# A change to a kernel

A Trainium2 kernel in Tile. Each change is traced through the code before it is run; then its result is given, and at the end why.

## The inputs

From the reference program:

~~~python
D_MODEL = 1024
BATCH = 1
SEQ = 1024
DEPTH = 2
DEC_BATCH = 8
DEC_SEQ = 1
PAST_LEN = 2048
PAGE_SIZE = 128
HEAD_DIM = 64
DILATED_GROUPS = ((128, 1), (512, 4), (2048, 16))
N_DIL = len(DILATED_GROUPS)
HEADS_PER_GROUP = 4
ATT_QKV = N_DIL * HEADS_PER_GROUP * HEAD_DIM
ATT_OUT = HEADS_PER_GROUP * HEAD_DIM
CONV_DIM = D_MODEL - ATT_OUT
CONV_WIDTH = 31
D_IN = 3 * ATT_QKV + 2 * CONV_DIM
D_FF = 4 * D_MODEL
ROT_DIM = HEAD_DIM // 4
ROPE_THETA = 500000.0
BLK = 128
ATT_SCALE = HEAD_DIM ** -0.5
RMS_EPS = 1e-6
LN_EPS = 1e-5
NEG_INF = -1e30
kernel_name = "hybrid_dilated_attn_conformer_decoder_step"
_drawn_inputs = setup_inputs
def setup_inputs(seed: int = 0) -> dict:
    key = jax.random.key(seed)
    ks = jax.random.split(key, 20)
    f32 = jnp.float32
    def nrm(k, shape, scale):
        return jax.random.normal(k, shape, f32) * scale
    def kv_shape(w):
        return (DEPTH, DEC_BATCH, 2, min(w, PAST_LEN), HEADS_PER_GROUP, HEAD_DIM)
    return {
        "x_prompt": nrm(ks[0], (BATCH, SEQ, D_MODEL), 1.0),
        "x_sample": nrm(ks[1], (DEC_BATCH, DEC_SEQ, D_MODEL), 1.0),
        "cache_kv_w128": nrm(ks[2], kv_shape(DILATED_GROUPS[0][0]), 1.0),
        "cache_kv_w512": nrm(ks[3], kv_shape(DILATED_GROUPS[1][0]), 1.0),
        "cache_kv_w2048": nrm(ks[4], kv_shape(DILATED_GROUPS[2][0]), 1.0),
        "state_conv": nrm(ks[5], (DEPTH, DEC_BATCH, CONV_WIDTH - 1, CONV_DIM), 0.5),
        "w_in": nrm(ks[6], (DEPTH, D_MODEL, D_IN), D_MODEL ** -0.5),
        "w_o": nrm(ks[7], (DEPTH, D_MODEL, D_MODEL), D_MODEL ** -0.5),
        "conv_w": nrm(ks[8], (DEPTH, CONV_WIDTH, CONV_DIM), CONV_WIDTH ** -0.5),
        "conv_b": nrm(ks[9], (DEPTH, CONV_DIM), 0.02),
        "conv_ln_g": 1.0 + nrm(ks[10], (DEPTH, CONV_DIM), 0.02),
        "conv_ln_b": nrm(ks[11], (DEPTH, CONV_DIM), 0.02),
        "norm_mix": 1.0 + nrm(ks[12], (DEPTH, D_MODEL), 0.02),
        "norm_ffn": 1.0 + nrm(ks[13], (DEPTH, D_MODEL), 0.02),
        "w_up": nrm(ks[14], (DEPTH, D_MODEL, D_FF), D_MODEL ** -0.5),
        "w_down": nrm(ks[15], (DEPTH, D_FF, D_MODEL), D_FF ** -0.5),
        "norm_final": 1.0 + nrm(ks[16], (D_MODEL,), 0.02),
    }
def setup_inputs(seed=0):
    import zlib
    import numpy as np
    out = dict(_drawn_inputs(seed))
    spreads = {}
    factors = {'conv_ln_g': 3.756, 'conv_ln_b': 4.519, 'norm_final': 8.102, 'norm_ffn': 4.282}
    for name, (base, spread) in spreads.items():
        noise = np.random.default_rng([zlib.crc32(name.encode()), seed]).standard_normal(out[name].shape)
        drawn = base * np.exp(spread * noise) if base else spread * noise
        out[name] = jnp.asarray(drawn.astype(out[name].dtype))
    for name, factor in factors.items():
        out[name] = (out[name] * factor).astype(out[name].dtype)
    return out
~~~

## The kernel

This version passes the check below. Parts that the changes do not touch are left out, as marked.

~~~python
from contextlib import ExitStack, contextmanager, nullcontext
import concourse.bass as bass
import concourse.tile as tile
from concourse import mybir
from concourse._compat import with_exitstack
F32 = mybir.dt.float32
F32R = mybir.dt.float32r
AF = mybir.ActivationFunctionType
ALU = mybir.AluOpType
AX = mybir.AxisListType
PSUM = bass.MemoryType.PSUM
DRAM = bass.MemoryType.DRAM
P = 128
D = 1024
KD = D // P
SEQ = 1024
NB = 8
TOK = SEQ + NB
DEPTH = 2
HD = 64
GROUPS = ((128, 1), (512, 4), (2048, 16))
CD = 768
NCT = CD // P
# ... lines 24 to 26 left out
ASCALE = HD ** -0.5
BANKS = {'mm': 2, 'sc': 2, 'tr': 2, 'pv': 1, 'ln': 1}
# ... lines 29 to 33 left out
NORM_LATER = 0
QCHUNKS = ((0, 512), (512, 256), (768, 264))
CHUNKS = ((0, 384), (384, 384), (768, 264))
NORM_ROUNDS = tuple((c,) for c in CHUNKS)
LN_ROUNDS = (CHUNKS,)
TH = TOK // 2
TQ = TH // 2
HALVES = ((0, TH), (TH, TH))
QUARTERS = tuple((TQ * i, TQ) for i in range(4))
PRODUCTS = (("a12", "b21"), ("a11", "b11"), ("s2", "t2"), ("s1", "t1"), ("s3", "t3"), ("s4", "b22"), ("a22", "t4"))
LAST = (("a11", "b11"), ("s2", "t2"), ("s1", "t1"), ("s3", "t3"), ("s4", "b22"), ("a22", "t4"), ("a12", "b21"))
GROUP_SOON = 420
# ... lines 46 to 51 stand in the diff
    if u[0] == "g":
        return (2304 + P * u[1], 3072 + P * u[1])
    if u[0] == "v":
        return (1536 + 256 * u[1], 1664 + 256 * u[1])
    return (256 * u[1] + P * u[2], 768 + 256 * u[1] + P * u[2])
NPIECE = len(UNITS) * 4 + 16 + (DFF // FCH) * 16
@with_exitstack
def tile_hybrid_decoder_step(
    ctx: ExitStack,
    tc: tile.TileContext,
    xT: bass.AP,
    caches,
# ... lines 64 to 78 left out
):
    nc = tc.nc
    const = ctx.enter_context(tc.tile_pool(name="const", bufs=1))
    wp = ctx.enter_context(tc.tile_pool(name="wp", bufs=1))
    xs = ctx.enter_context(tc.tile_pool(name="xs", bufs=1))
    tp = ctx.enter_context(tc.tile_pool(name="tp", bufs=1))
    dp = ctx.enter_context(tc.tile_pool(name="dp", bufs=1, space=DRAM))
    state = {"piece": 0, "next": 0, "bank": 0, "norm": 1, "lent": []}
    def open_banks(name):
        state["scope"] = ExitStack()
        state["ps"] = state["scope"].enter_context(tc.tile_pool(name=name, bufs=1, space=PSUM, reuse_waits="tile"))
        for tag in ("sc", "mm", "tr", "pv", "ln"):
            bank(tag, f"first_{tag}{name}")
    def ps_mm(name):
        if state["lent"]:
            return bank(state["lent"].pop(0), name)
        return bank("mm", name)
    def bank(tag, name):
        return state["ps"].tile([P, 512], F32, tag=tag, name=name, bufs=BANKS[tag])
    open_banks("ps0")
    banks = ("mm", "sc", "tr", "mm", "sc", "tr", "pv")
    def ps_any(name):
        state["bank"] += 1
        return bank(banks[state["bank"] % 7], name)
    def ps_x(name):
        return bank("ln", name)
    def ps_n(name):
        state["norm"] += 1
        return bank(("ln", "tr")[state["norm"] % 2], name)
    def ps_s(name):
        return state["ps"].tile([P, 2, 256], F32, tag="sc", name=name, bufs=2)
    def ps_t(name):
        return state["ps"].tile([P, 4, P], F32, tag="tr", name=name, bufs=2)
    def ps_o(name):
        return state["ps"].tile([P, 4, P], F32, tag="pv", name=name, bufs=1)
    NC_L = 34
    prm = const.tile([P, DEPTH * NC_L + 8], F32, name="prm")
# ... lines 116 to 126 left out
    spread = const.tile([P, 4, P], F32, name="spread")
    nc.gpsimd.memset(spread, 0.0)
    for q in range(4):
        nc.gpsimd.memset(spread[32 * q:32 * q + 32, q, :], 1.0 / 32)
    copies = []
    @contextmanager
    def later(off):
        tc.cur_priority += off
        yield
        tc.cur_priority -= off
# ... lines 137 to 142 left out
        raw = pool.tile([P, 2, 256], F32, tag=tag, name=f"raw{i}", bufs=bufs)
# ... lines 144 to 150 left out
        hi = wp.tile([P, 2, 256], F32R, tag="whi", name=f"whi{name}", bufs=5)
# ... lines 152 to 161 left out
    def ws_job(out, pieces, f, xh, xl, lo, n):
        nk = 2 * len(pieces)
        for k in range(nk):
            wh, wl = pieces[k // 2]
# ... lines 166 to 170 left out
    for l in range(DEPTH):
        for b in range(NB):
            for kv in range(2):
                for g, (win, _) in enumerate(GROUPS):
# ... lines 175 to 177 left out
                    parts = max(1, win // 512)
# ... lines 179 to 185 left out
    class InOrder:
        def __init__(self):
            self.last = None
        def __call__(self, emit):
            with tc.issue_after(self.last.ins) if self.last else nullcontext():
                self.last = emit()
# ... lines 192 to 194 left out
    def big(name, dt=F32):
        return tp.tile([P, TOK], dt, tag="big", name=name, bufs=3)
    def act(k, name):
        return tp.tile([P, TOK], F32, tag="act", name=name, bufs=NCT) if k < NCT else big(name)
    def spare(name):
        return tp.tile([P, TOK], F32, tag="out", name=name, bufs=2)
    def norm_split(xk, gcol, nm, by_chunks=False):
        xh, xl, acc = [], [], None
# ... lines 203 to 212 left out
                acc = tp.tile([P, TOK], F32, tag="acc", name=f"acc{nm}", bufs=1)
# ... lines 214 to 226 left out
    def rstd_from(acc, n, eps, nm, tmp, rounds, bank_of=ps_x, more=()):
        r = tmp(f"rq{nm}")
        parts = (acc, *more)
# ... lines 230 to 252 left out
    def quarter_sums(p, sq, first=True, last=True):
        m = TH // 4
        for q in range(4):
            state["sum"] = nc.tensor.matmul(p[32 * q:32 * q + 32, 0:m], ones[:, 0:32], sq[:, m * q:m * q + m], start=first, stop=last,
                                            tile_position=(0, 32 * q), skip_group_check=True)
    def rstd_sums(acc, a, nm, p, more=()):
        parts = (acc[:, a:a + TH], *more)
# ... lines 260 to 275 left out
                state["sum"] = nc.tensor.matmul(b[:, m * q:m * q + m], spread[:, 2 * c + q, :], y, start=True, stop=True)
# ... lines 277 to 283 left out
    def layer(l, x_dram, xin, last):
        nm = f"L{l}"
        xh, xl, rstd, norm_rest = xin
        with ExitStack() as pa:
            ap_ = pa.enter_context(tc.tile_pool(name=f"A{l}", bufs=1, reuse_waits="tile"))
# ... lines 289 to 315 left out
            srow = ap_.tile([P, 3, 32], F32, tag="srow", name=f"srow{nm}")
# ... lines 317 to 438 left out
            def spread_q(p, zq):
                for b0 in range(0, NB, 4):
                    kc = ap_.tile([P, 4, P], F32, tag="kvc", name=f"kq{nm}_{p}{b0}", bufs=2)
# ... lines 442 to 445 left out
                    qb = ps_x(f"qb{nm}_{p}{b0}")
# ... lines 447 to 451 left out
            def qk_unit(g, p, pieces):
# ... lines 453 to 468 left out
                nc.vector.tensor_reduce(snew[:, 2 * p:2 * p + 2, g], prod.rearrange("p (h d) -> p h d", d=HD),
                                        axis=AX.X, op=ALU.add)
                kT = ap_.tile([P, 8, P], F32, tag="kT", name=f"kT{nm}_{g}{p}", bufs=2)
                qT = []
                for half in range(2):
# ... lines 474 to 493 left out
                    nc.scalar.activation(q, tq, AF.Copy, scale=-ASCALE)
# ... lines 495 to 497 left out
            def attend(g, p, qT, kT):
                if g not in stat:
                    stat[g] = ap_.tile([P, 8, 8], F32, tag="stat", name=f"stat{nm}_{g}", bufs=2)
                o_t = spare(f"O{nm}_{g}{p}")
                O = o_t[:, 0:SEQ]
                for half in range(2):
                    po = ps_o(f"po{nm}_{g}{p}{half}")
                    for n0 in range(4 * half, 4 * half + 4, 2):
                        tiles = []
                        sh = [ps_s(f"s{nm}_{g}{p}{n0}{h}") for h in range(2)]
                        for i in range(2):
# ... lines 509 to 511 left out
                            for h in range(2):
                                hs = slice(HD * h, HD * h + HD)
# ... lines 514 to 516 left out
                        for i, (n, blocks, w) in enumerate(tiles):
# ... lines 518 to 520 left out
                            for h in range(2):
                                c = 2 * p + h
                                nc.vector.tensor_tensor_reduce(
                                    out=sm[:, h, :w], in0=sh[h][:, i, :w], in1=mk, scale=1.0, scalar=3.0e38,
                                    op0=ALU.add, op1=ALU.min, accum_out=stat[g][:, n, c:c + 1])
                                nc.scalar.activation(sm[:, h, :w], sm[:, h, :w], AF.Exp, bias=stat[g][:, n, c:c + 1], scale=-1.0,
                                                     accum_out=stat[g][:, n, 4 + c:5 + c])
                        for sm, (n, blocks, w) in zip(sms, tiles):
# ... lines 529 to 535 left out
                            for h in range(2):
                                for b in range(nbk):
                                    v = vt[g][blocks[b]]
                                    nc.tensor.matmul(po[HD * h:HD * h + HD, n - 4 * half, :],
                                                     v[:, P * p + HD * h:P * p + HD * h + HD],
# ... lines 541 to 558 left out
                    for n in range(8):
                        if g == 1:
                            nc.gpsimd.dma_start(sd.rearrange("(b i q) s -> q b i s", b=2, q=4)[n // 2, n % 2],
                                                stat[g][:, n, :])
                        else:
                            nc.gpsimd.dma_start(sd.rearrange("(c r) s -> r c s", r=16)[2 * n:2 * n + 2], stat[g][:, n, :])
                    nc.gpsimd.dma_start(mst[:, g - 1], sd.rearrange("(n p) s -> p n s", p=P))
            def sample_scores(g):
                dil = GROUPS[g][1]
                for b in range(0, NB, 2):
                    kc = ap_.tile([P, 2, 256], F32, tag="kvc", name=f"kc{nm}_{g}{b}", bufs=2)
                    qb = ap_.tile([P, 2, 256], F32, tag="kvc", name=f"qb{nm}_{g}{b}", bufs=2)
# ... lines 571 to 579 stand in the diff
                for g in range(3):
                    nc.tensor.transpose(pt[:32, g, :], srow[:, g, :], ident)
                sT = ap_.tile([32, 3, P], F32, tag="sm", name=f"sTs{nm}", bufs=2)
                nc.vector.tensor_copy(sT, pt[:32, 0:3, :])
                pn = ps_t(f"pm{nm}")
                nc.tensor.matmul(pn[:32, 0, 0:12], sel_t, snew.rearrange("p h g -> p (h g)"), start=True, stop=True)
                dg = ap_.tile([32, 3, 4], F32, tag="dg", name=f"dm{nm}")
                nc.vector.tensor_tensor(dg, pn[:32, 0, 0:12].rearrange("p (h g) -> p g h", g=3),
                                        sel[:, NB:].unsqueeze(1).to_broadcast([32, 3, 4]), op=ALU.mult)
                sn = ap_.tile([32, 3], F32, tag="sn", name=f"sn{nm}")
                nc.vector.tensor_reduce(sn, dg, axis=AX.X, op=ALU.add)
                sm = ap_.tile([32, 8], F32, tag="ssm", name=f"ssm{nm}")
                nc.vector.tensor_reduce(sm[:, 0:1], sT.rearrange("p g k -> p (g k)"), axis=AX.X, op=ALU.max)
                nc.vector.tensor_reduce(sm[:, 1:2], sn, axis=AX.X, op=ALU.max)
                nc.vector.tensor_scalar(sm[:, 2:3], sm[:, 0:1], sm[:, 1:2], -ASCALE, op0=ALU.max, op1=ALU.mult)
                nc.scalar.activation(sT, sT, AF.Exp, bias=sm[:, 2:3], scale=ASCALE, accum_out=sm[:, 3:4])
                nc.scalar.activation(sn, sn, AF.Exp, bias=sm[:, 2:3], scale=ASCALE, accum_out=sm[:, 4:5])
                nc.vector.tensor_tensor(sm[:, 5:6], sm[:, 3:4], sm[:, 4:5], op=ALU.add)
                nc.vector.reciprocal(sm[:, 6:7], sm[:, 5:6])
                nc.vector.tensor_scalar(sT, sT, sm[:, 6:7], None, op0=ALU.mult)
                nc.vector.tensor_scalar(sn, sn, sm[:, 6:7], None, op0=ALU.mult)
# ... lines 601 to 606 left out
                nc.vector.tensor_tensor(dg, sn.unsqueeze(1).to_broadcast([32, 4, 3]),
                                        sel[:, NB:].unsqueeze(2).to_broadcast([32, 4, 3]), op=ALU.mult)
# ... lines 609 to 613 left out
            def sample_values(pk_s, pn_s):
                vacc = []
                for g in range(3):
                    for i in range(2):
# ... lines 618 to 626 left out
                        nc.vector.tensor_tensor(v3, v3, pk_s[:, g, 16 * i:16 * i + 16].unsqueeze(2).to_broadcast([P, 16, HD]),
                                                op=ALU.mult)
# ... lines 629 to 631 left out
                for g in range(3):
                    vn = ap_.tile([NB, 4, HD], F32, tag="kvc", name=f"vnew{nm}_{g}", bufs=2)
                    nc.gpsimd.dma_start(vn.rearrange("p h d -> p (h d)"), vdram[g])
                    nc.vector.tensor_tensor(vn, vn, pn_s[:, :, g:g + 1].to_broadcast([NB, 4, HD]), op=ALU.mult)
# ... lines 636 to 685 left out
                acc = tp.tile([P, TOK], F32, tag="acc", name=f"lnacc{nm}", bufs=1)
# ... lines 687 to 734 left out
            ch, cl = [None] * KD, [None] * KD
            def cat_split(k, src, halves):
                h = xs.tile([P, TOK], F32R, tag="xh", name=f"ch{nm}_{k}", bufs=8)
                lo = xs.tile([P, TOK], F32R, tag="xl", name=f"cl{nm}_{k}", bufs=8)
# ... lines 739 to 754 left out
            for j in range(NCT):
# ... lines 756 to 763 left out
            def w_job(part, un, f, pieces, k0, nk, lo, w, bank_of):
                p = bank_of(f"wo{nm}_{part}{un}{f}{lo}")
                ws_job(p, pieces, P * f, ch[k0:k0 + nk], cl[k0:k0 + nk], lo, w)
                xo = x[2 * un + f][:, lo:lo + w]
                nc.vector.tensor_tensor(xo, xo, p[:, :w], op=ALU.add)
        def w_job(un, f, pieces, lo, w):
            p = ps_mm(f"wo{nm}_{un}{f}{lo}")
            ws_job(p, pieces, P * f, ch[2:], cl[2:], lo, w)
            xo = x[2 * un + f][:, lo:lo + w]
            nc.vector.tensor_tensor(xo, xo, p[:, :w], op=ALU.add)
        for un in range(3):
            pieces = [next_piece() for _ in range(3)]
            for f in range(2):
                for lo, w in CHUNKS:
                    w_job(un, f, pieces, lo, w)
        state["scope"].close()
        with ExitStack() as pb:
            bp = pb.enter_context(tc.tile_pool(name=f"B{l}", bufs=1, reuse_waits="tile"))
            pf = pb.enter_context(tc.tile_pool(name=f"pf{l}", bufs=1, space=PSUM, reuse_waits="tile"))
            base = l * NPIECE + len(UNITS) * 4 + 16
            def pair(tag, name):
                return pf.tile([P, 2, 512], F32, tag=tag, name=name, bufs=2)
            def parts_of(op, name):
                out = []
                for i in range(2):
                    if op in ("t3", "b11", "t2", "t1", "b12"):
                        hl = [xs.tile([P, TOK], F32R, tag=t, name=f"{op}{t}{name}{i}", bufs=8) for t in ("xh", "xl")]
                    else:
                        hl = [bp.tile([P, TOK], F32R, tag=t, name=f"{op}{t}{name}{i}", bufs=6) for t in ("oh", "ol")]
                    out.append(tuple(t.rearrange("p (k t) -> p k t", k=2) for t in hl))
                return out
            def held(ids):
                h, lo = (bp.tile([P, TOK], F32R, tag=t, name=f"{t}w{ids[0]}", bufs=6) for t in ("oh", "ol"))
                out = []
                for j, i in enumerate(ids):
                    raw = load_piece(i, wp, "raw", RAW)
                    hv, lv = (t[:, 512 * j:512 * j + 512].rearrange("p (a b) -> p a b", a=2) for t in (h, lo))
                    nc.scalar.activation(hv, raw, AF.Copy)
                    nc.vector.tensor_tensor(lv, raw, hv.bitcast(F32), op=ALU.subtract)
                    out.append((hv, lv))
                return out
            def block(out, f, pieces, parts, first, last):
                for q in range(2):
                    for k, (h, lo_t) in enumerate(parts):
                        wh, wl = (t[:, k % 2, P * f:P * f + P] for t in pieces[k // 2])
                        h, lo_t = (t[:, TQ * q:TQ * q + TQ] for t in (h, lo_t))
                        o = out[:, q, 0:TQ]
                        nc.tensor.matmul(o, wh, h, start=first and k == 0, stop=False, skip_group_check=True)
                        nc.tensor.matmul(o, wh, lo_t, start=False, stop=False, skip_group_check=True)
                        nc.tensor.matmul(o, wl, h, start=False, stop=last and k == len(parts) - 1, skip_group_check=True)
            i0 = state["next"]
            with later(-min(PIECE_SOON, tc.cur_priority)):
                last_un = [piece_at(i) for i in (i0, i0 + 1, i0 + 2)]
                last_att, first_att = piece_at(i0 + 6), piece_at(i0 + 3)
            with later(-min(GROUP_SOON, tc.cur_priority)):
                w_att = [first_att, *held((i0 + 4, i0 + 5)), last_att]
                w0 = {"a11": held((base, base + 1)), "a21": held((base + 4, base + 5))}
            acc = tp.tile([P, TOK], F32, tag="acc", name=f"accf{nm}", bufs=1)
            class Norm:
                def __init__(self, a):
                    self.a, self.sq, self.n = a, [], 0
                def take(self, k):
                    xk = x[k][:, self.a:self.a + TH]
                    nc.gpsimd.dma_start(x_scr[:, k, self.a:self.a + TH], xk)
                    self.n += 1
                    cs = slice(self.a, self.a + TH)
                    if self.n == 1:
                        nc.scalar.activation(acc[:, cs], xk, AF.Square)
                        return
                    sq = spare(f"sqf{nm}{k}{self.a}")[:, 0:TH]
                    nc.scalar.activation(sq, xk, AF.Square)
                    if self.n > KD - 2:
                        self.sq.append(sq)
# ... lines 837 to 846 stand in the diff
                    nc.scalar.activation(acc[:, self.a:self.a + TH].rearrange("p (q n) -> p q n", q=2), b[:, :, 0:TQ], AF.Copy)
                def scale(self, ks):
                    for k in ks:
                        xk = x[k][:, self.a:self.a + TH]
                        mm = nc.vector.scalar_tensor_tensor(xk, xk, prow(l, "ffn", k), acc[:, self.a:self.a + TH], op0=ALU.mult, op1=ALU.mult)
                    return mm
            norms = [Norm(a) for a, _ in HALVES]
            def cat(ks, a):
                return [(ch[k][:, a:a + TH], cl[k][:, a:a + TH]) for k in ks]
            def add_to(k, a, p):
                xo = x[k][:, a:a + TH].rearrange("p (q n) -> p q n", q=2)
                with later(-min(LAST_SOON, tc.cur_priority)):
                    return nc.vector.tensor_tensor(xo, xo, p[:, :, 0:TQ], op=ALU.add)
            def projection(t, beside=(), scaling=()):
                a, norm = HALVES[t][0], norms[t]
                order, scaling = InOrder(), list(scaling)
                def take(k, p):
                    if scaling:
                        order(lambda: add_to(k, a, p))
                        for emit in (scaling.pop(0), scaling.pop(0)):
                            order(emit)
                    else:
                        add_to(k, a, p)
                    norm.take(k)
                out = [pair("pa", f"wl{nm}{t}{f}") for f in range(2)]
                for f in range(2):
                    block(out[f], f, last_un, cat(range(2, KD), a), True, False)
                    if beside:
                        beside[f]()
                for f in range(2):
                    block(out[f], f, w_att[3:], cat(range(2), a), False, True)
# ... lines 878 to 884 stand in the diff
            def splits(op, src):
                o = ops[op] = parts_of(op, f"U{nm}")
                def split(i):
                    h, lo_t = (t[:, i % 2, :] for t in o[i // 2])
                    nc.scalar.activation(h, src(i), AF.Copy)
                    return nc.vector.tensor_tensor(lo_t, src(i), h.bitcast(F32), op=ALU.subtract)
                return [lambda i=i: split(i) for i in range(4)]
            def split_tokens(op, src):
                for split in splits(op, src):
                    split()
            b11, b12 = (lambda i: x[i][:, 0:TH]), (lambda i: x[i][:, TH:])
            b21, b22 = (lambda i: x[4 + i][:, 0:TH]), (lambda i: x[4 + i][:, TH:])
            projection(0)
            nc.scalar.activation(first_table, x[0][:, 0:1], AF.Abs_reciprocal_sqrt)
            scales = [lambda k=k: norms[0].scale((k,)) for k in range(KD)]
            projection(1, (norms[0].sums, norms[0].spread),
                       (*scales[4:], *splits("b21", b21), *scales[:4], *splits("b11", b11)))
            with later(-min(GROUP_SOON, tc.cur_priority)):
                w0 |= {"a12": [piece_at(base + 2), piece_at(base + 3)], "a22": [piece_at(base + 6), piece_at(base + 7)]}
            c0 = {}
# ... lines 905 to 912 stand in the diff
                            out[n, f] = pair("pa" if n[1:2] == "1" else "pb", f"{n}u{nm}{f}")
                        parts = [(h[:, k, :], lo_t[:, k, :]) for h, lo_t in ops[op] for k in range(2)]
                        block(out[n, f], f, w0[blk], parts, first, not first)
                        if (n, blk, f) in beside:
                            beside[n, blk, f]()
                        if not first:
                            if f == 0:
                                c0[n] = (tp.tile([P, TOK], F32, tag="acc", name=f"f11{nm}_0", bufs=1) if n == "f11" else
                                         spare(f"f21{nm}_0") if n == "f21" else
                                         tp.tile([P, TOK], F32, tag="act", name=f"{n}{nm}_0", bufs=NCT))
                            o = c0[n].rearrange("p (f q n) -> p f q n", f=2, q=2)[:, f]
                            nc.scalar.activation(o, out[n, f][:, :, 0:TQ], AF.Relu)
                            if f:
                                nc.scalar.activation(c0[n], c0[n], AF.Square)
            def second_half():
                norms[1].spread()
                norms[1].scale(range(4, 8))
# ... lines 930 to 936 stand in the diff
            for i in range(4):
                nc.vector.tensor_tensor(b11(i), b12(i), b11(i), op=ALU.subtract)
            for i in range(2):
                t2 = big(f"t2{nm}_{i}").rearrange("p (k t) -> p k t", k=2)
                for j in range(2):
                    nc.vector.tensor_tensor(t2[:, j, :], b22(2 * i + j), b11(2 * i + j), op=ALU.subtract)
                nc.scalar.activation(o[i][0], t2, AF.Copy)
                nc.vector.tensor_tensor(o[i][1], t2, o[i][0].bitcast(F32), op=ALU.subtract)
                for j in range(2):
                    nc.vector.tensor_tensor(b21(2 * i + j), b21(2 * i + j), t2[:, j, :], op=ALU.subtract)
            split_tokens("t1", b11)
            for i in range(4):
                nc.vector.tensor_tensor(b12(i), b22(i), b12(i), op=ALU.subtract)
            split_tokens("t3", b12)
            split_tokens("t4", b21)
            def group(name, idx, drain, order=PRODUCTS, beside={}, early=False):
                raw, w = {}, {}
                def load(blk):
                    raw[blk] = [load_piece(idx(blk, i), *((wp, "raw", RAW) if blk == "a12" else (bp, "rawb", 7))) for i in range(2)]
                def sums(step):
                    if step == "s2":
                        for n in ("s1", "s2"):
                            t = tp.tile([P, TOK], F32, tag="act", name=f"{n}{name}", bufs=NCT) if early else spare(f"{n}{name}")
                            raw[n] = [t[:, 512 * i:512 * i + 512].rearrange("p (a b) -> p a b", a=2) for i in range(2)]
                        todo = [("s1", "a21", "a22", ALU.add), ("s2", "s1", "a11", ALU.subtract), ("s3", "a11", "a21", ALU.subtract)]
                        raw["s3"], raw["s4"] = raw["a21"], raw["s2" if order is LAST else "a12"]
                    elif step == "s4" and order is LAST:
# ... lines 964 to 966 left out
                    if (step == "s4") == (order is LAST):
                        todo.append(("s4", "a12", "s2", ALU.subtract))
# ... lines 969 to 971 left out
                banks = {}
                with later(-min(GROUP_SOON, tc.cur_priority)):
                    for blk in ("a12", "a11", "a21", "a22"):
                        load(blk)
                for blk, op in order:
                    with later(-min(SUMS_SOON if early and blk == "s2" else GROUP_SOON, tc.cur_priority)):
                        sums(blk)
                    with later(-min(GROUP_SOON, tc.cur_priority)):
                        w = [split_piece(raw[blk][i], f"{blk}{name}{i}") for i in range(2)]
                        if (blk,) in beside:
                            beside[blk,]()
                    tag, first, last = {"a12": ("d", True, True), "a11": ("a", True, False), "s2": ("a", False, False),
                                        "s1": ("b", True, False), "s3": ("a", False, False), "s4": ("b", False, True),
                                        "a22": ("a", False, True)}[blk]
                    by_quarters = order is LAST and blk == LAST[-1][0]
                    for q, f in ((0, 0), (0, 1), (1, 0), (1, 1)) if by_quarters else ((0, 0), (1, 0), (0, 1), (1, 1)):
# ... lines 988 to 994 stand in the diff
                                wh, wl = (t[:, k % 2, P * f:P * f + P] for t in w[k // 2])
                                h, lo_t = (t[:, k % 2, TQ * q:TQ * q + TQ] for t in ops[op][k // 2])
                                o = out[:, q, 0:TQ]
                                nc.tensor.matmul(o, wh, h, start=first and k == 0, stop=False, skip_group_check=True)
                                nc.tensor.matmul(o, wh, lo_t, start=False, stop=False, skip_group_check=True)
                                mm = nc.tensor.matmul(o, wl, h, start=False, stop=last and k == 3, skip_group_check=True)
                        if "last" in beside:
                            beside["mm"] = mm
                        if by_quarters:
                            with later(-LAST_SOON):
                                beside["ending"](lambda: drain(blk, f, q, out[:, q, 0:TQ]))
                            if (blk, q, f) in beside:
                                beside[blk, q, f]()
                        elif q == 1:
                            with later(-LAST_SOON if order is LAST else 0):
                                drain(blk, f, None, out[:, :, 0:TQ])
                            if (blk, f) in beside:
                                beside[blk, f]()
            NG = DFF // FCH
            fd = [dp.tile([7, P, TOK], F32, tag=f"fd{g}", name=f"fd{nm}_{g}", bufs=1) for g in range(NG)]
            at = {op: i for i, (_, op) in enumerate(PRODUCTS)}
            two = lambda t: t.rearrange("p (f q n) -> p f q n", f=2, q=2)
            def fold(g, c):
                t = {n: big(f"{n}f{nm}_{g}") for n in ("t3", "t2", "t4")}
                t["t1"], t["b11"], t["b21"], t["b22"] = c["f12"], c["f11"], c["f21"], c["f22"]
                for o, a, b in (("t3", "b22", "t1"), ("t1", "t1", "b11"), ("t2", "b22", "t1"), ("t4", "b21", "t2")):
# ... lines 1021 to 1023 left out
            fold(0, c0)
            for g in range(1, NG):
                c = {}
                def drain(step, f, _, p, g=g, c=c):
                    def room(n):
                        if f == 0:
                            c[n] = tp.tile([P, TOK], F32, tag="act", name=f"{n}{nm}_{g}", bufs=NCT)
                        return two(c[n])[:, f]
                    def square(n):
                        if f == 1:
                            nc.vector.scalar_tensor_tensor(c[n], c[n], 0.0, c[n], op0=ALU.max, op1=ALU.mult)
# ... lines 1035 to 1038 left out
                    if step == "a12":
                        nc.scalar.activation(room("f11"), p, AF.Copy)
                    elif step == "a11":
                        add("f11")
# ... lines 1043 to 1050 left out
                    else:
                        nc.scalar.activation(room("f21"), p, AF.Relu)
                        if f == 1:
                            nc.scalar.activation(c["f21"], c["f21"], AF.Square)
                group(f"U{nm}_{g}", lambda blk, i, g=g: base + 16 * g + {"a11": 0, "a12": 2, "a21": 4, "a22": 6}[blk] + i, drain, early=g == 1)
                fold(g, c)
            y = []
            for k in range(KD):
# ... lines 1059 to 1061 left out
            for c in range(NG // 2):
                ops.clear()
                for _, op in PRODUCTS:
                    o = ops[op] = parts_of(op, f"D{nm}_{c}")
                    for i in range(2):
                        h, lo_t = o[i]
                        nc.gpsimd.dma_start(lo_t.rearrange("p k t -> p (k t)").bitcast(F32), fd[2 * c + i][at[op]])
                        if op not in ("b22", "t4"):
                            nc.scalar.activation(h, lo_t.bitcast(F32), AF.Copy)
                            nc.vector.tensor_tensor(lo_t, lo_t.bitcast(F32), h.bitcast(F32), op=ALU.subtract)
                def last_operands():
                    for op in ("b22", "t4"):
                        for h, lo_t in ops[op]:
# ... lines 1075 to 1077 left out
                for u in range(2):
# ... lines 1079 to 1088 left out
                    group(f"D{nm}_{c}{u}", lambda blk, i, c=c, u=u: base + 16 * (2 * c + i) + 8 + 4 * u
                          + {"a11": 0, "a12": 1, "a21": 2, "a22": 3}[blk], drain,
                          *((LAST, last.steps(y, pair)) if c == NG // 2 - 1 and u == 1 else
                            (PRODUCTS, {("s1",): last_operands} if u == 0 else {})))
            state["next"] = base + 16 * NG
        if l < DEPTH - 1:
            open_banks(f"ps{l + 1}")
    early = []
    def first(k):
# ... lines 1098 to 1107 left out
    class Last:
        def __init__(self, l):
            self.l = l
        def steps(self, y, pair):
            self.y, self.pair = y, pair
            self.ordered = InOrder()
            self.acc = tp.tile([P, TOK], F32, tag="acc", name=f"accl{self.l}", bufs=1)
            self.begun, self.more = set(), {TH: [], 0: [], TQ: []}
            self.xh, self.xl = {}, {}
            self.beside = b = {"last": [], "mm": None}
            b |= {("s2", 1): self.first, ("s3", 1): lambda: self.second(6), ("s4", 1): lambda: self.second(4), ("a22", 0): self.third, ("a22", 1): self.fourth,
                    ("a12", 0, 0): lambda: self.scaled(1), ("a12", 0, 1): lambda: (self.quarter(0), self.scaled(2)),
                    ("a12", 1, 0): lambda: (self.sums(0), self.scaled(3)),
                    ("a12", 1, 1): lambda: (self.quarter(1), self.scaled(1), self.close(0), self.sums(1), self.close(1)),
                    "ending": self.ending}
            return b
        def ending(self, emit):
            if self.l == DEPTH - 1:
                self.ordered(emit)
            else:
                emit()
        def take(self, k, a, n):
            x, cs = self.y[k][:, a:a + n], slice(a, a + n)
            if self.l < DEPTH - 1:
                g = prow(self.l + 1, "mix", k)
                if k not in self.xh:
                    for t, to in (("xh", self.xh), ("xl", self.xl)):
                        to[k] = xs.tile([P, TOK], F32R, tag=t, name=f"{t}m{self.l + 1}_{k}", bufs=8)
                nc.scalar.activation(self.xh[k][:, cs], x, AF.Copy, scale=g)
                nc.vector.scalar_tensor_tensor(self.xl[k][:, cs], x, g, self.xh[k][:, cs].bitcast(F32), op0=ALU.mult, op1=ALU.subtract)
                nc.sync.dma_start(x_scr[:, k, cs], x)
            if a // TQ in self.begun:
                name = f"sql{self.l}{k}{a}"
                sq = (spare(name) if self.l < DEPTH - 1 else xs.tile([P, TOK], F32, tag="xl", name=name, bufs=8))[:, 0:n]
                nc.scalar.activation(sq, x, AF.Square)
                if a == TH and (self.l == DEPTH - 1 or k < 6) or a == 0 and n == TH and k == 7 and self.l == DEPTH - 1:
                    self.more[a].append(sq)
                elif self.l == DEPTH - 1 and n == TQ:
# ... lines 1146 to 1148 left out
            else:
                nc.scalar.activation(self.acc[:, cs], x, AF.Square)
                self.begun |= set(range(a // TQ, (a + n) // TQ))
        def out(self, k, a, n):
            cs = slice(a, a + n)
            xc = self.y[k][:, cs]
            self.ordered(lambda: nc.vector.scalar_tensor_tensor(xc, xc, prm[:, DEPTH * NC_L + k:DEPTH * NC_L + k + 1],
                                                                self.acc[:, cs], op0=ALU.mult, op1=ALU.mult))
            (nc.scalar if a == TQ and k % 2 else nc.sync).dma_start(yT[:, k, cs], xc)
        def scaled(self, n):
            if self.l == DEPTH - 1:
                for _ in range(n):
                    self.out(self.next, TH, TH)
                    self.next += 1
        def first(self):
            for k in range(4):
                self.take(k, 0, TOK)
        def second(self, k):
            with later(-LAST_SOON):
                self.take(k, TH, TH)
                self.take(k + 1, TH, TH)
        def third(self):
# ... lines 1171 to 1182 stand in the diff
        def quarter(self, q):
            for k in (4, 5):
# ... lines 1185 to 1193 stand in the diff
                    mm = nc.tensor.matmul(p, ones, sq, start=i == 0, stop=i == len(parts) - 1)
            self.beside["last"].append(mm)
            vt = spare(f"rqy{q}")
            self.v, self.t = vt[:, 0:TQ], vt[:, TQ:2 * TQ]
            y = self.acc[:, cs]
            nc.scalar.activation(y, p, AF.Abs_reciprocal_sqrt, scale=1.0 / D, bias=eps_of[1e-6])
            nc.scalar.activation(self.v, p, AF.Identity, scale=-0.5 / D, bias=half_eps)
            nc.scalar.activation(self.t, y, AF.Square)
        def close(self, q):
            if self.l < DEPTH - 1:
                return
            y, t, v = self.acc[:, TQ * q:TQ * q + TQ], self.t, self.v
            self.ordered(lambda: nc.vector.tensor_tensor(t, t, v, op=ALU.mult))
            self.ordered(lambda: nc.vector.scalar_tensor_tensor(y, t, 1.5, y, op0=ALU.add, op1=ALU.mult))
            for k in range(KD):
                self.out(k, TQ * q, TQ)
        def rest(self):
            def sums():
                self.power = rstd_sums(self.acc, 0, f"l{self.l}", ps_x(f"rsl{self.l}"))
            return sums, lambda: rstd_spread(self.power, self.acc, 0, ps_n)
    x_scr = dp.tile([P, KD, TOK], F32, tag="xscr", name="x_scr", bufs=1)
    h, lo, acc, sq = norm_split(first, lambda k: prow(0, "mix", k), "m0", True)
# ... lines 1216 to 1219 left out
    cwt = const.tile([P, DEPTH, NCT, CW], F32, name="cwt")
    with tc.issue_after(state["load"].ins):
# ... lines 1222 to 1226 left out
    hsum = const.tile([P, DEPTH, NCT, 16], F32, name="hsum")
    nc.vector.tensor_copy(hsum[:, :, :, 15], cwt[:, :, :, 0])
    nc.vector.tensor_tensor(hsum[:, :, :, 0:15], cwt[:, :, :, 30:0:-2], cwt[:, :, :, 29::-2], op=ALU.add)
    cb2 = const.tile([P, DEPTH, NCT], F32, name="cb2")
    for l in range(DEPTH):
        nc.vector.tensor_scalar(cb2[:, l], prm[:, NC_L * l + 16:NC_L * l + 16 + NCT], 2.0, None, op0=ALU.mult)
    rstd_from(acc, D, 1e-6, "m0", spare, NORM_ROUNDS, ps_n, (sq,))
    xin = (h, lo, acc, None)
    for l in range(DEPTH):
        src = (lambda k: xT[:, k, :]) if l == 0 else (lambda k: x_scr[:, k, :])
        last = Last(l)
        layer(l, src, xin, last)
        if l < DEPTH - 1:
            xin = (last.xh, last.xl, last.acc, last.rest())
_KV = ("cache_kv_w128", "cache_kv_w512", "cache_kv_w2048")
def _constants(np):
# ... lines 1243 to 1253 left out
    def trig(t):
        ang = t.astype(np.float32)[..., None] * inv
        cos, sin = np.cos(ang.astype(np.float64)), np.sin(ang.astype(np.float64))
        return np.stack([np.concatenate([cos, cos], axis=-1), np.concatenate([-sin, sin], axis=-1)], axis=-2).astype(np.float32)
    rope = np.stack([trig(t) for t in (t0, t1, t2)], axis=1)
    rope_s = np.broadcast_to(trig(np.array([2048])), (NB, 2, 16))
    r = np.arange(32)[:, None]
    sel = np.concatenate([r // 4 == np.arange(NB)[None, :], r % 4 == np.arange(4)[None, :]], axis=1).astype(np.float32)
    return masks, rope, np.ascontiguousarray(rope_s), np.eye(P, dtype=np.float32), sel, np.ascontiguousarray(sel[:, 0:NB].T)
def _layout(np, v):
    xT = np.concatenate([v["x_prompt"][0].T, v["x_sample"][:, 0].T], axis=1)
    xT = xT.reshape(KD, P, TOK).transpose(1, 0, 2)
# ... lines 1266 to 1268 left out
    for l in range(DEPTH):
        w_in, w_o, up, down = v["w_in"][l], v["w_o"][l], v["w_up"][l], v["w_down"][l]
        for u in UNITS:
            a, b = unit_cols(u)
            unit(np.concatenate([w_in[:, a:a + P], w_in[:, b:b + P]], axis=1))
# ... lines 1274 to 1296 left out
def _build(arrays):
# ... lines 1298 to 1300 left out
    ins = [nc.dram_tensor(f"in_{i}_dram", a.shape, mybir.dt.from_np(a.dtype), kind="ExternalInput").ap()
# ... lines 1302 to 1323 left out
~~~

## The check

Each version is built for the chip and then run in the instruction-level simulator with its race detector on. The run must end, and the outputs must be finite and agree with the reference within bounds. A version can fail by a data race, a semaphore race, a deadlock, NaN or inf, wrong values, a read of memory that it has not written, or a refusal by the build. The simulator fills memory that was never written with NaN and refuses most reads of bytes that still belong to an earlier tile. Tile gives a tile its slot at its first write; tiles of one tag take their slots in the order in which the code first writes them, while other ready work may be reordered; a deadlock over slots is found when the kernel is built.

## Change 1, to the kernel above

~~~diff
--- before.py
+++ after.py
@@ -46,6 +46,7 @@
 SUMS_SOON = 200
 LAST_SOON = 900
 GATE_SOON = 300
+SCORES_LATER = 600
 STEPS = (('g', 0), ('v', 2), ('g', 1), ('g', 2), ('qk', 2, 0), ('at', 2, 0), ('qk', 2, 1), ('at', 2, 1), ('g', 3), ('v', 1), ('g', 4), ('qk', 1, 0), ('at', 1, 0), ('g', 5), ('qk', 0, 0), ('qk', 1, 1), ('ln',), ('at', 1, 1), ('v', 0), ('at', 0, 0), ('qk', 0, 1), ('mg', 0), ('sv',), ('at', 0, 1), ('mg', 1))
 UNITS = tuple(s for s in STEPS if s[0] in ("g", "v", "qk"))
 def unit_cols(u):
@@ -571,9 +572,10 @@
                     nc.sync.dma_start(kc, caches[g][l, b:b + 2, 0].rearrange("b (i s) h d -> i s b (h d)", s=dil)[:, 0])
                     nc.gpsimd.dma_start(qb.rearrange("p b d -> p (b d)"),
                                         qdram[g][b:b + 2, :].rearrange("b d -> (b d)").unsqueeze(0).to_broadcast([P, 512]))
-                    nc.vector.tensor_tensor(kc, kc, qb, op=ALU.mult)
-                    nc.vector.tensor_reduce(srow[:, g, 4 * b:4 * b + 8], kc.rearrange("p b (h d) -> p (b h) d", d=HD),
-                                            axis=AX.X, op=ALU.add)
+                    with later(SCORES_LATER):
+                        nc.vector.tensor_tensor(kc, kc, qb, op=ALU.mult)
+                        nc.vector.tensor_reduce(srow[:, g, 4 * b:4 * b + 8], kc.rearrange("p b (h d) -> p (b h) d", d=HD),
+                                                axis=AX.X, op=ALU.add)
             mst = ap_.tile([P, 2, 8, 8], F32, tag="mst", name=f"mst{nm}")
             def sample_softmax():
                 pt = ps_t(f"sT{nm}")
@@ -837,10 +839,10 @@
                     else:
                         nc.vector.tensor_tensor(acc[:, cs], acc[:, cs], sq, op=ALU.add)
                 def sums(self):
-                    p = pair("pb", f"rsf{nm}{self.a}")[:, 0, :]
+                    p = pair("pa" if self.a else "pb", f"rsf{nm}{self.a}")[:, 0, :]
                     self.y = rstd_sums(acc, self.a, f"f{nm}", p, self.sq)
                 def spread(self):
-                    b, m = pair("pb", f"rbf{nm}{self.a}"), TH // 4
+                    b, m = pair("pa" if self.a else "pb", f"rbf{nm}{self.a}"), TH // 4
                     for q in range(4):
                         nc.tensor.matmul(b[:, q // 2, m * (q % 2):m * (q % 2) + m], spread[:, q, :], self.y, start=True, stop=True,
                                          skip_group_check=True)
@@ -878,7 +880,7 @@
                     take(6 + f, out[f])
                 for un in range(3):
                     for f in range(2):
-                        p = pair(("pb", "pa", "pa")[(2 * un + f) % 3], f"wa{nm}{t}{un}{f}")
+                        p = pair(("pb", "pa", "pb")[un], f"wa{nm}{t}{un}{f}")
                         block(p, f, w_att[un:un + 1], cat(range(2), a), True, True)
                         take(2 * un + f, p)
             ops = {}
@@ -905,8 +907,9 @@
             def first_chunk(t, beside={}):
                 names = ("f11", "f21") if t == 0 else ("f12", "f22")
                 out = {}
-                for n, blk, op in zip(names * 2, ("a12", "a22", "a11", "a21"), ("b21", "b21", "b11", "b11") if t == 0 else
-                                      ("b22", "b22", "b12", "b12")):
+                for n, blk, op in zip(names * 2 if t else (names[0], names[0], names[1], names[1]),
+                                      ("a12", "a22", "a11", "a21") if t else ("a12", "a11", "a22", "a21"),
+                                      ("b22", "b22", "b12", "b12") if t else ("b21", "b11", "b21", "b11")):
                     first = (n, 0) not in out
                     for f in range(2):
                         if first:
@@ -930,7 +933,7 @@
                 split_tokens("b22", b22)
                 norms[1].scale(range(4))
                 split_tokens("b12", b12)
-            first_chunk(0, {("f11", "a12", 0): norms[1].sums, ("f21", "a22", 0): second_half})
+            first_chunk(0, {("f11", "a11", 1): norms[1].sums, ("f21", "a22", 0): second_half})
             first_chunk(1)
             o = ops["t2"] = parts_of("t2", f"U{nm}")
             ops["t1"] = None
@@ -988,7 +991,7 @@
                         if first and q == 0:
                             banks[tag, f] = pair("pa" if tag == "a" else "pb", f"p{tag}{name}{f}")
                         elif by_quarters and q == 1:
-                            banks[tag, f] = pair("pa", f"p{tag}{name}{f}b")
+                            banks[tag, f] = pair(("pa", "pb")[f], f"p{tag}{name}{f}b")
                         out = banks[tag, f]
                         with tc.issue_after(beside["last"][-1].ins) if beside.get("last") else nullcontext():
                             for k in range(4):
@@ -1171,12 +1174,15 @@
             with later(-LAST_SOON), tc.issue_after(self.beside["mm"].ins):
                 self.power = rstd_sums(self.acc, TH, f"l{self.l}", self.pair("pb", f"rsl{self.l}")[:, 0, :], self.more[TH])
             self.beside["last"].append(state["sum"])
-        def fourth(self):
+        def spread_second(self):
             with later(-LAST_SOON), tc.issue_after(self.beside["mm"].ins):
                 b = self.pair("pa", f"rbh{self.l}")
                 rstd_spread(self.power, self.acc, TH, lambda n: b[:, int(n[-1]), :])
             self.beside["last"].append(state["sum"])
+        def fourth(self):
             self.next = 0
+            if self.l == DEPTH - 1:
+                self.spread_second()
             for k in (6, 7):
                 self.take(k, 0, TH)
             self.scaled(1)
@@ -1185,9 +1191,11 @@
                 self.take(k, TQ * q, TQ)
         def sums(self, q):
             if self.l < DEPTH - 1:
+                if q == 0:
+                    self.spread_second()
                 return
             cs = slice(TQ * q, TQ * q + TQ)
-            p = self.p = self.pair("pb", f"rsq{q}")[:, 0, 0:TQ]
+            p = self.pair("pb", f"rsq{q}")[:, 0, 0:TQ]
             parts = [self.acc[:, cs], *(sq[:, cs] for sq in self.more[0] if sq.shape[-1] == TH), *(sq for sq in self.more[TQ * q] if sq.shape[-1] == TQ)]
             with tc.issue_after(self.beside["mm"].ins):
                 for i, sq in enumerate(parts):
~~~

### Trace

1. The diff in order.
 - `SCORES_LATER = 600` is a new constant.
 - `sample_scores`: the multiply into `kc` and the reduce into `srow` move under `later(SCORES_LATER)`. Tags touched: `kvc` (bufs 2) and `srow`.
 - `Norm.sums` and `Norm.spread`: the PSUM pair comes from `pa` when `self.a` is nonzero, and otherwise from `pb`.
 - `projection`: the tags for `wa` go from pb,pa,pa,pb,pa,pa to pb,pb,pa,pa,pb,pb.
 - `first_chunk(0)`: the block order goes from f11/a12, f21/a22, f11/a11, f21/a21 to f11/a12, f11/a11, f21/a22, f21/a21.
 - The `beside` key for `norms[1].sums` goes from `("f11","a12",0)` to `("f11","a11",1)`.
 - `group`: the second-quarter pair of the last block is `pa` for f=0 and `pb` for f=1.
 - `Last`: `fourth` is split, and `spread_second` is called in `fourth` for the last layer or in `sums(0)` for the other. `self.p` becomes a local.

2. Scores. `later` adds 600 to `tc.cur_priority` and takes it off afterwards, so only priority changes. Could the delay starve `kvc`? Per trip, `kc` and `qb` occupy both slots, and both are released after the multiply and the reduce. These need only the two DMAs of the same trip: b=0 fills `srow[:, g, 0:8]`, b=2 fills 8:16, and b=6 fills 24:32. Later `kvc` tiles wait for these instructions, which wait for nothing later. `srow` is read by the transposes in `sample_softmax`, and Tile tracks that dependency. The place closes.

3. Pair budget. `pair` makes `[P, 2, 512]` F32, 4096 bytes per partition, so two banks. Tags `pa` and `pb` with bufs 2 give 2·2·2 = 8 banks, which is all of PSUM by the Trainium skill's page "PSUM — Partial Sum Buffer". No tag has a third slot.

4. `projection`. `out` takes both `pa` slots. In projection(1), `beside[0]` and `beside[1]` are `norms[0].sums` and `spread` with a=0, so they stay on `pb`. Then `take(6)` and `take(7)` read both `pa` pairs. Trips un=0 use `pb` twice, un=1 `pa` twice, un=2 `pb` twice. Is a `pb` pair of un=2 held up by something later? The readers of un=0 are `add_to(0)` and `add_to(1)`, which are emitted before. In projection(1) the `order` chain puts each add and two scaling steps in emission order, and the scaling steps read `acc[:, 0:TH]`, written by `norms[0].spread` earlier. The chain runs forward, so it closes.

5. `first_chunk(0)`, run by hand. `zip` gives (f11,a12,b21), (f11,a11,b11), (f21,a22,b21), (f21,a21,b11).
 - Trip 1: `first` is true. f=0 makes the f11/0 pair in `pa`, and f=1 makes the f11/1 pair in `pa`, since `n[1:2] == "1"`. Both `pa` slots are held. No `beside` key matches.
 - Trip 2, f=0: `first` is false. `block` finishes f11/0. No key matches. Then `c0["f11"]` is made by `tp.tile([P, TOK], F32, tag="acc", name=f"f11{nm}_0", bufs=1)`, and `nc.scalar.activation(o, out[n, f][:, :, 0:TQ], AF.Relu)` writes it.
 - Trip 2, f=1: `block` finishes f11/1, then `norms[1].sums` is called, then the Relu of f11/1 writes the other half of `c0["f11"]`.
 - Trip 3, f=0: f21/0 in `pb`, then `second_half`: `norms[1].spread()`, then the `scale` calls.

6. Does `sums` get a `pa` slot? `self.a` is TH, so `pair("pa", ...)` is the third `pa` tile while f11/0 and f11/1 occupy both slots. The f11/0 slot is released only after its Relu has read it. By itself that is a forward wait: PE waits for ACT, and the Relu was emitted earlier. The remaining question is what that Relu needs.

7. The Relu's output slot. `c0["f11"]` has tag `acc` in pool `tp` with bufs=1. The preceding tile of that tag is `acc = tp.tile([P, TOK], F32, tag="acc", name=f"accf{nm}", bufs=1)`, the accumulator of both `Norm` objects. The new tile gets the slot at its first write, which is this Relu, and only after every accessor of `accf` is done. Accessors of `accf` that are still outstanding:
 - `norms[1].sums`: `rstd_sums(acc, self.a, ...)`, whose `parts = (acc[:, a:a + TH], *more)` reads columns TH to TOK;
 - `norms[1].spread`: the activation that writes `acc[:, self.a:self.a + TH]`;
 - `norms[1].scale(range(4, 8))` and `scale(range(4))`: `acc[:, self.a:self.a + TH]` as an operand.
 All are emitted after the first Relu of f11.

8. Following the wait round.
 - Relu of f11/0 waits for the `acc` slot, hence for `norms[1].scale`.
 - `scale` reads what `norms[1].spread` writes, so it waits for `spread`.
 - `spread` multiplies `self.y` from `sums`, so it waits for `sums`.
 - `sums` writes a `pa` tile, so it waits for f11/0 or f11/1 to be released.
 - f11/0 is released by its Relu. f11/1 is released by its own Relu, which writes the same `c0["f11"]` and needs the same `acc` slot.
 The circle closes. Could reordering break it? First writes of a tag follow code order, so neither `accf` nor the `pa` pairs can be overtaken, and neither tag has a spare slot. Priority does not help, because no member becomes ready. Lines 260 to 275 are left out, but the quarter sums go to the passed `p`, and `parts` is printed.

9. The `acc` half stands without `pa` too. Even if `sums` had a free bank, could `spread` run ahead? It could, and the Relu would only wait for scaling; the loop is therefore made by the move to `pa` together with the new order. In the old order, trip 1 called `sums` on `pb`, and trip 2 (f21/a22, f=0) called `second_half`, so all uses of `accf` preceded the first Relu of f11 and used no `pa` slot.

10. Remaining places, briefly. In `group`, the last block with q=0 takes two `pb` pairs. Then q=1 takes `pa` for f=0 and `pb` for f=1, and the earlier drains release them in order. `spread_second` in `sums(0)` for layer 0 comes after `third` has set `self.power`, and `third` is called at ("a22",0), before a12. In the last layer `fourth` still calls it first. `sums` uses local `p`, and the printed lines show no other reader of `self.p`. Each is an ordinary pair with an earlier drain; nothing here fails before `first_chunk(0)` of layer 0.

11. Weighing. The circle at the first `first_chunk(0)` depends on slot counts and code order alone, so it holds on every schedule, and the build's slot allocation meets it before any value is computed. No data race or wrong value can come first, since no run begins. The forecast is a deadlock over the `acc` and `pa` slots, found while building.

Verdict before the run: it deadlocks (chance of passing: 3 in 100).

### Result

The version deadlocked.

~~~text
DeadlockException: Deadlock detected!
Tile raw109_7498 (needed by I-7499, InstDMACopy from kernel.py::145) is waiting for a slot of tag 'rawb' of pool 'B0' (bufs=7); all of that tag's slots are held by raw108_7496, raw92_7032, raw93_7034, raw96_7037, raw97_7039, raw98_7042, raw99_7044.
Tile raw111_7493 (needed by I-7494, InstDMACopy from kernel.py::145) is waiting for a slot of tag 'raw' of pool 'wp' (bufs=3); all of that tag's slots are held by raw110_7491, raw94_7027, raw95_7030.
Tile whia12UL0_11_7051 (needed by I-7053, InstActivation from kernel.py::154) is waiting for a slot of tag 'whi' of pool 'wp' (bufs=5); all of that tag's slots are held by whi78_6455, whi79_6461, whi82_6468, whi83_6474, whia12UL0_10_7047.
Tile rsfL0516_6578 (needed by I-6579, InstMatmult from kernel.py::257) is waiting for a slot of tag 'pa' of pool 'pf0' (bufs=2); all of that tag's slots are held by f11uL00_6478, f11uL01_6503.
Tile f11L0_0_6552 (needed by I-6553, InstActivation from kernel.py::927) is waiting for a slot of tag 'acc' of pool 'tp' (bufs=1); all of that tag's slots are held by accfL0_5969.
Tile f21L0_0_6711 (needed by I-6712, InstActivation from kernel.py::927) is waiting for a slot of tag 'out' of pool 'tp' (bufs=2); all of that tag's slots are held by sqfL04516_6429, sqfL05516_6450.
If the tiles on a line above must be live at the same time, raise bufs= for their tag or give some of them another tag.
  line 1320, in kernel: nc = _build(arrays)
  line 1312, in _build: with tile.TileContext(nc, schedule_with_timeline_sim=True) as tc:
~~~

## Trying a fix

Steps 6 to 8 found this fault: `rsfL0516` waits for tag `pa` (bufs=2), held by `f11uL00` and `f11uL01`; `f11L0_0` waits for tag `acc` (bufs=1), held by `accfL0`. A repair must serve both `sums` and `spread` outside `pa`.

~~~diff
--- before.py
+++ after.py
@@ -840,8 +840,8 @@
                         nc.vector.tensor_tensor(acc[:, cs], acc[:, cs], sq, op=ALU.add)
                 def sums(self):
-                    p = pair("pa" if self.a else "pb", f"rsf{nm}{self.a}")[:, 0, :]
+                    p = pair("pb", f"rsf{nm}{self.a}")[:, 0, :]
                     self.y = rstd_sums(acc, self.a, f"f{nm}", p, self.sq)
                 def spread(self):
-                    b, m = pair("pa" if self.a else "pb", f"rbf{nm}{self.a}"), TH // 4
+                    b, m = pair("pb", f"rbf{nm}{self.a}"), TH // 4
                     for q in range(4):
                         nc.tensor.matmul(b[:, q // 2, m * (q % 2):m * (q % 2) + m], spread[:, q, :], self.y, start=True, stop=True,
~~~

The `pb` sequence becomes two `wa` pairs, `rsf`, f21/0, `rbf`, f21/1. The adds free the first two, `rsf` frees a slot for `rbf`, and `rbf` frees it for f21/1, so two slots suffice. Scaling then releases `accf` and the f11 Relus follow. PSUM stays at eight banks. The new order and the moved calls stay. A risk remains in the left-out lines of `rstd_sums` and in the later groups, which this build had not completed. Chance of passing: 86 in 100.

The patched version passed the check.

The pass confirms the circle and shows that two `pb` slots serve the calls; the patched version was not run on a chip. The patch cures the fault but gives up the move to `pa`, and f11's Relus still wait for scaling in `acc`. "A repair must serve both" is too strong: another free slot for f11's Relu output would open `pa`. The two lines were changed together.

## Why change 1 failed

The rule comes from the code and the build's message: a tile's slot is freed only after its last accessor, so a helper must not wait for a slot whose release needs the slot of a tile that the helper still has to use, where that tile's tag has no free slot. In the earlier passing kernel `sums` and `spread` used `pb`, where f21 held one slot at most when they were called, so every use of `accf` could finish before f11's Relu.

On a chip. The build stops while the instructions are being ordered, so no program exists and nothing reaches a chip.

The trace in hindsight. Steps 6 to 8 decided it. Step 9 is wrong in "the loop is therefore made by the move to `pa` together with the new order". The move alone suffices. In the old order with `pa`, `sums` could borrow the second slot before f11/1, but `spread`, called after f21/a22 f=0, would find both `pa` slots held by f11, whose Relu needs `acc`, which needs `spread` (not run). For the same reason a free bank for `sums` alone would not let `spread` run ahead, as that step has it. With `pb`, the new order leaves a slot for both calls, which the patched version bears out. Step 4 is inexact on one point: eight of the sixteen entries of `scaling` are splits, which read `x` and not `acc`, though its chain still runs forward. Step 8 left the unprinted lines 260 to 275 aside rightly. The later places of step 10 were not reached by the failing build; the patched version passed with them unchanged.

To carry over. When a change moves a helper's scratch tile to another tag, list who holds that tag at the call, then check whether freeing those holders needs a new slot of a tag with none free, and whether a tile that holds one still has to be read or written by the helper or by an instruction that waits for it.
